# A change to a kernel

A Trainium2 kernel in raw Bass. Each change is traced through the code before it is run; then its result is given, and at the end why.

## The inputs

From the reference program:

~~~python
D_MODEL = 1024
BATCH = 1
SEQ = 256
DEPTH = 2
N_HEADS = 16
N_KV_GROUPS = 2
HEADS_PER_GROUP = N_HEADS // N_KV_GROUPS
HEAD_DIM = 64
N_KV_PARTS = 6
N_BRANCH = 3
L_CMP = 32
STRIDE_CMP = 16
L_SLC = 64
N_SEL = 16
WINDOW = 512
Q_CHUNK = 64
CONV_WIDTH = 31
FFN_HIDDEN = -(-(8 * D_MODEL) // (3 * 256)) * 256
EPS = 1e-6
NEG = -1e30
FORCE = 1e9
DEPTH_2 = 1
N_MEM = 256
D_MIX = D_MODEL
ML_HEADS = 4
ML_DH = D_MIX // 2 // ML_HEADS
ML_W = ML_HEADS * ML_DH
ML_CHUNK = 64
CONV_W = 4
FX_HEADS = 8
FX_DH = (D_MIX - ML_W) // FX_HEADS
FX_W = FX_HEADS * FX_DH
Q_BLOCK = 128
X_HEADS = 4
X_DH = D_MODEL // X_HEADS
D_FF = 4 * D_MODEL
IN_SIZES = (2 * ML_W, ML_W, ML_W, ML_HEADS, ML_HEADS, FX_W, FX_W, FX_W, FX_HEADS)
IN_COLS = 4 * ML_W + 2 * ML_HEADS + 3 * FX_W + FX_HEADS
_drawn_inputs = setup_inputs
def setup_inputs(seed=0):
    out = dict(first_inputs(seed))
    for name, value in second_inputs(seed + 1).items():
        if name != "x":
            out[name + "_2"] = value
    return out
def setup_inputs(seed=0):
    import zlib
    import numpy as np
    out = dict(_drawn_inputs(seed))
    spreads = {}
    factors = {'a_ln_b': 3.12,
     'cmp_pos_k': 8.0,
     'b_norm': 4.921,
     'ml_conv_b_2': 8.0,
     'ml_b_i_2': 64.0,
     'ml_b_f_2': 34.936,
     'fx_b_f_2': 26.168,
     'ln_x_2': 5.077,
     'ln_mem_2': 3.583}
    for name, (base, spread) in spreads.items():
        noise = np.random.default_rng([zlib.crc32(name.encode()), seed]).standard_normal(out[name].shape)
        drawn = base * np.exp(spread * noise) if base else spread * noise
        out[name] = __import__('jax').numpy.asarray(drawn.astype(out[name].dtype))
    for name, factor in factors.items():
        out[name] = (out[name] * factor).astype(out[name].dtype)
    return out
~~~

## The kernel

This version passes the check below. Parts that the changes do not touch are left out, as marked.

~~~python
from contextlib import ExitStack
import concourse.bass as bass
from concourse import mybir
F32 = mybir.dt.float32
F32R = mybir.dt.float32r
ACT = mybir.ActivationFunctionType
ALU = mybir.AluOpType
AX = mybir.AxisListType
P = 128
S, D = 256, 1024
TT = S // P
KT = D // P
EPS = 1e-6
# ... lines 14 to 17 left out
FT = F // P
HEADS, GROUPS, DH = 16, 2, 64
NCMP = 15
# ... lines 21 to 24 left out
RAWS, SPLITS = 4, 3
# ... lines 26 to 28 left out
XKV_BANK = [4, 5, 0, 1, 2, 3, 4, 5]
# ... lines 30 to 32 left out
CONV, FFN0, NSA, FFN1, MID, IN2, MEM, CROSS, FF, LAST = range(10)
def build_kernel(nc, a, out):
    col, n = {}, 0
    for name, rows in VECS:
        col[name] = n
# ... lines 38 to 40 left out
    with ctx:
        def sb(name, shape, dt=F32):
            return ctx.enter_context(nc.sbuf_tensor(name, shape, dt))
        def halves(name, shape):
            return sb(name + "_hi", shape, F32R), sb(name + "_lo", shape, F32R)
        def sem(name):
            return ctx.enter_context(nc.semaphore(name))
# ... lines 48 to 50 left out
        scaled = sb("scaled", [P, TT, D])
        xn = halves("xn", [P, KT, S])
# ... lines 53 to 55 left out
        PAD = TAPS - 1
# ... lines 57 to 63 left out
        ident = sb("ident", [P, P])
        ones = sb("ones", [P, P])
        mean_w = sb("mean_w", [P, P])
        vecT = sb("vecT", [P, P])
# ... lines 68 to 75 left out
        soft = sb("soft", [P, 2, 800])
        softf = soft[:, :, :].rearrange("p a b -> p (a b)")
        pt = sb("pt", [P, 2, 1024])
# ... lines 79 to 84 stand in the diff
        hid = sb("hid", [P, 2, NCMP])
        kcmp = sb("kcmp", [P, GROUPS, NCMP])
        vcmp = sb("vcmp", [NCMP, GROUPS * DH])
# ... lines 88 to 95 left out
        bank = [ctx.enter_context(nc.psum_tensor(f"bank{i}", [P, 512], F32)) for i in range(8)]
# ... lines 97 to 115 left out
        memraw = actf[:, 0:2048].rearrange("p (t n) -> p t n", t=TT)
# ... lines 117 to 126 left out
        vecs_loaded = sem("vecs_loaded")
        vecs_loaded_pool = sem("vecs_loaded_pool")
        small_loaded = sem("small_loaded")
# ... lines 130 to 136 stand in the diff
        conv_link = sem("conv_link")
        conv_dve = sem("conv_dve")
        silu_hi = sem("silu_hi")
# ... lines 140 to 144 left out
        consts_built = sem("consts_built")
        bias_built = sem("bias_built")
        h_ready = sem("h_ready")
# ... lines 148 to 154 stand in the diff
        out_ready = sem("out_ready")
        pre_turned = sem("pre_turned")
        pre_copied = sem("pre_copied")
        up_done = sem("up_done")
        gate_act = sem("gate_act")
        glu_done = sem("glu_done")
# ... lines 161 to 212 left out
        def chunk(stage, parts, by=None, to_split=True, cols=SLOT):
# ... lines 214 to 222 left out
        def wide(stage, w, start, width, by=None):
# ... lines 224 to 238 left out
        UP0 = {"pw1": 0, "ffn0": KT, "ffn1": KT + FT, "ff": KT + 2 * FT}
# ... lines 240 to 242 left out
        def ffn_chunks(which, acc):
            stage, w, down = f"ffn{which}", a["ffn_w_in"][which], a["ffn_w_out"][which]
# ... lines 245 to 294 left out
            def through(c):
                while at[0] <= min(c, len(chunks) - 1):
                    if is_split[at[0]]:
                        emit(at[0], nth[at[0]])
                    at[0] += 1
            return through
        stage_before = {FFN0: "pw2", NSA: "ffn0_out", FFN1: "b_out", MID: "ffn1_out", CROSS: "out2",
                        FF: "xo", LAST: "ff_out"}
        def last_before(k):
            return chunk_of[stage_before[k]][-1]
        turning = [CONV, FFN0, NSA, FFN1, IN2, MEM, CROSS, FF]
        gains = {CONV: [("a_norm", 0)], FFN0: [("ffn_norm", 0)], NSA: [("kv_norm", 0), ("b_norm", 0)],
                 FFN1: [("ffn_norm", 8)], IN2: [("ln1_2", 0)], MEM: [("ln_mem_2", 0)],
                 CROSS: [("ln_x_2", 0)], FF: [("ln2_2", 0)]}
        xn_before, n = {}, 0
        for k in turning:
            xn_before[k] = n
            n += 4 * len(gains[k])
        h_order = [FFN0, NSA, FFN1, MID, IN2, CROSS, FF, LAST]
# ... lines 314 to 321 stand in the diff
            return [(t, c) for c in range(2) for t in range(TT)]
        def tok(t):
            return slice(P * t, P * t + P)
# ... lines 325 to 338 left out
        def _(sp):
# ... lines 340 to 342 left out
            for c, parts in enumerate(chunks):
                if c >= RAWS:
                    last = c - RAWS
                    if is_split[last]:
                        sp.wait_ge(split_lo, nth[last] + 1)
                    else:
                        sp.wait_ge(*freed[last])
# ... lines 350 to 357 left out
        def _(pool):
            for dst, src in pool_loads:
                pool.dma_start(dst, src).then_inc(vecs_loaded_pool, 16)
            nc.gpsimd.memset(ident[:, :], 0.0).then_inc(pool_step, 1)
            nc.gpsimd.memset(nhalf[:, :], -0.5).then_inc(pool_step, 1)
            nc.gpsimd.memset(mean_w[:, :], 1.0 / D).then_inc(pool_step, 1)
# ... lines 364 to 374 left out
            nc.gpsimd.affine_select(out=ident[:, :], in_=ident[:, :], compare_op=ALU.not_equal, fill=1.0,
                                    base=0, pattern=[[-1, P]], channel_multiplier=1).then_inc(consts_built, 1)
            def mask(m, pattern, base, step):
                nc.gpsimd.affine_select(out=m, in_=m, compare_op=ALU.is_ge, fill=NEG, base=base,
                                        pattern=pattern, channel_multiplier=step).then_inc(consts_built, 1)
# ... lines 380 to 385 left out
            nc.gpsimd.affine_select(out=valid[:, :], in_=valid[:, :], compare_op=ALU.is_ge, fill=0.0,
                                    base=-31, pattern=[[0, 1]], channel_multiplier=1).then_inc(consts_built, 1)
            def root(k):
# ... lines 389 to 396 stand in the diff
            for k in (CONV, FFN0):
                root(k)
            pool.wait_ge(h_ready, h_count(FFN0, 1))
            pool.wait_ge(consts_built, 9)
            for i in range(HEADS):
                slope = 2.0 ** (-8.0 * (i + 1) / HEADS)
                nc.gpsimd.tensor_scalar(biases[:, i, 0:3 * P], dist8[:, :], slope, None, ALU.mult)
                nc.gpsimd.tensor_scalar(biases[:, i, 3 * P:3 * P + 32],
                                        dist8c[:, :, :].rearrange("p a b -> p (a b)"), slope, None,
                                        ALU.mult).then_inc(bias_built, 1)
# ... lines 407 to 409 left out
            nc.gpsimd.tensor_scalar(den[:, 4, :], den[:, 3, :], 1.0 / MLD, EPS, ALU.mult,
                                    ALU.add).then_inc(ml_ms, 1)
# ... lines 412 to 416 left out
        def _(sc):
            for dst, src in act_loads:
                sc.dma_start(dst, src).then_inc(vecs_loaded, 16)
# ... lines 420 to 426 left out
            sc.dma_start(gain_row[:, :], a["final_norm"].rearrange("(a n) -> a n", a=1)
                         .broadcast_to([P, D])).then_inc(gains_loaded, 16)
            sc.dma_start(gain_ml[:, :], a["ml_norm_2"].broadcast_to([P, MLH * MLD])).then_inc(gains_loaded, 16)
            def split(c, m):
                sc.wait_ge(raw_loaded[c % RAWS], loads_through(c))
                if m >= SPLITS:
                    sc.wait_ge(*freed[of_split[m - SPLITS]])
                n = used_cols[c]
# ... lines 435 to 463 stand in the diff
                    sc.wait_ge(diag_used, g - NDIAG + 1)
                for q in range(m):
                    j = TAPG * (g % 4) + q
                    x = nc.scalar.activation(diag[:, g % NDIAG, q, :], ident[:, :], ACT.Copy,
                                             scale=tapT[:, ft, j:j + 1])
                x.then_inc(diag_built, 1)
            for ft in range(KT):
                through(chunk_of["pw1"][ft] + 2)
                sc.wait_ge(up_done, ft + 1)
                if ft >= 4:
                    sc.wait_ge(glu_done, ft - 3)
# ... lines 475 to 480 left out
            for ft in range(CONV_DVE, KT):
# ... lines 482 to 486 left out
                nc.scalar.activation(v[:, ft, :], bank[4 + n][:, 0:S], ACT.Identity,
                                     bias=vecT[:, col["a_dw_b"] + ft:col["a_dw_b"] + ft + 1]).then_inc(conv_out, 1)
            for j in range(2):
                sc.wait_ge(centred, j + 1)
                nc.scalar.activation(actf[:, D * j:D * j + D], vf[:, D * j:D * j + D],
                                     ACT.Square).then_inc(squared, 1)
            sc.wait_ge(rstd_row, 1)
            nc.scalar.activation(softf[:, 0:S], softf[:, 0:S], ACT.Sqrt).then_inc(std_ready, 1)
            for ft in range(KT):
                sc.wait_ge(normed, ft // 4 + 1)
                nc.scalar.activation(v[:, ft, :], v[:, ft, :], ACT.Silu,
                                     bias=vecT[:, col["a_ln_b"] + ft:col["a_ln_b"] + ft + 1],
                                     scale=vecT[:, col["a_ln_g"] + ft:col["a_ln_g"] + ft + 1]
                                     ).then_inc(silu_ready, 1)
            def ffn_act(which):
                stage = f"ffn{which}"
# ... lines 503 to 546 left out
            def nsa_evac(i):
# ... lines 548 to 551 left out
                nc.scalar.activation(pt[0:NCMP, i % 2, 768 + P:1024], bank[5][0:NCMP, 384:512],
                                     ACT.Copy).then_inc(pt_act, 1)
            def out_hi(pv, dst, src):
                sc.wait_ge(pv_done, pv)
                nc.scalar.activation(dst, src, ACT.Copy).then_inc(o_hi, 1)
# ... lines 557 to 567 left out
            sc.dma_start(memraw, mem_src).then_inc(mem_loaded, 16)
            h_squares(FFN1)
            take_hi(FFN1)
            ffn_act(1)
            h_squares(MID)
            h_squares(IN2)
# ... lines 574 to 583 stand in the diff
                nc.scalar.activation(u[:, 2 * b:2 * b + 2, PAD:PAD + S],
                                     bank[b][:, :].rearrange("p (f t) -> p f t", f=2),
                                     ACT.Copy).then_inc(in2_act, 1)
            through(chunk_of["ml_v"][1] + 2)
            for ft in range(KT):
# ... lines 589 to 594 left out
            for b in range(4):
                through(chunk_of["fx_q"][0] + b + 2)
                sc.wait_ge(in2_done, 7 + b)
                nc.scalar.activation(qTf[:, 512 * b:512 * b + 512], bank[b][:, :], ACT.Copy).then_inc(in2_act, 1)
# ... lines 599 to 605 left out
            for b in range(8):
                through((chunk_of["xkv_k"][b] if b < 4 else chunk_of["xkv_v"][2 * (b // 2) - 3]) + 2)
                sc.wait_ge(xkv_done, b + 1)
                dst = memk[:, 2 * b:2 * b + 2, :].rearrange("p f t -> p (f t)") if b < 4 else \
                    memv[:, b % 2, 512 * (b // 2 - 2):512 * (b // 2 - 2) + 512]
                nc.scalar.activation(dst, bank[XKV_BANK[b]][:, :], ACT.Copy).then_inc(xkv_act, 1)
# ... lines 612 to 685 left out
            for g in range(D_FF // S):
# ... lines 687 to 691 left out
                sc.wait_ge(glu_done, n + 1)
                if g >= 2:
                    sc.wait_ge(*freed[chunk_of["ff_out"][g - 2]])
                nc.scalar.activation(ffa[0][:, 2 * (g % 2):2 * (g % 2) + 2, :].rearrange("p f t -> p (f t)"),
                                     ptf[:, 512 * (g % 4):512 * (g % 4) + 512], ACT.Copy).then_inc(ffa_hi, 1)
            h_squares(LAST)
        @block.vector
        def _(ve):
# ... lines 700 to 704 left out
            def less_hi(dst, src, hi):
                return nc.vector.tensor_tensor(dst, src, hi.bitcast(F32), ALU.subtract)
            def split(c, m):
                ve.wait_ge(split_hi, m + 1)
# ... lines 709 to 748 stand in the diff
                    if c == 1:
# ... lines 750 to 756 stand in the diff
            nc.vector.tensor_copy(tapT[:, :, :].rearrange("p k c -> p (k c)"),
                                  bank[5][:, 0:KT * (TAPS + TAPS2)]).then_inc(pre_copied, 1)
# ... lines 759 to 765 stand in the diff
                ve.wait_ge(gate_act, ft + 1)
                b = col["a_pw1_b"] + ft
                nc.vector.scalar_tensor_tensor(
                    out=u[:, ft, PAD:PAD + S], in0=bank[ft % 4][:, 0:S], scalar=vecT[:, b:b + 1],
                    in1=softf[:, S * (ft % 4):S * (ft % 4) + S], op0=ALU.add, op1=ALU.mult).then_inc(glu_done, 1)
# ... lines 771 to 774 left out
            ve.wait_ge(glu_done, 2)
            taps_before = 0
            for fts in ((0, 1), (2, 3), (4,)):
                for j in range(TAPS):
                    if j % 4 == 3 and tasks:
                        tasks.pop(0)()
                    for f, ft in enumerate(fts):
                        tap, dst, src = tapT[:, ft, j:j + 1], v[:, ft, :], u[:, ft, j:j + S]
                        b = col["a_dw_b"] + ft
                        if j == 0:
                            ve.wait_ge(glu_done, ft + 1)
# ... lines 786 to 795 left out
            for j in range(2):
                part = v[:, 4 * j:4 * j + 4, :]
                nc.vector.tensor_tensor(part, part, bank[0][:, 0:S].unsqueeze(1).broadcast_to([P, 4, S]),
                                        ALU.subtract).then_inc(centred, 1)
            ve.wait_ge(stat_done, 2)
            nc.vector.tensor_scalar(softf[:, 0:S], bank[1][:, 0:S], EPS, None, ALU.add).then_inc(rstd_row, 1)
            ve.wait_ge(std_ready, 1)
            link(nc.vector.reciprocal(softf[:, S:2 * S], softf[:, 0:S]))
            for j in range(2):
                part = v[:, 4 * j:4 * j + 4, :]
                nc.vector.tensor_tensor(part, part, softf[:, S:2 * S].unsqueeze(1).broadcast_to([P, 4, S]),
                                        ALU.mult).then_inc(normed, 1)
            for g in range(4):
                ve.wait_ge(silu_ready, 2 * g + 2)
                part = (slice(None), slice(2 * g, 2 * g + 2))
                nc.vector.tensor_copy(xn[0][part], v[part]).then_inc(silu_hi, 1)
                ve.wait_ge(silu_hi, g + 1)
# ... lines 813 to 821 stand in the diff
                    through(chunk_of[stage + "_in"][ft] + 2)
                    n, b = UP0[stage] + ft, slice(S * (ft % 4), S * (ft % 4) + S)
                    ve.wait_ge(gate_act, n + 1)
                    nc.vector.tensor_tensor(ptf[:, b], bank[ft % 4][:, S:2 * S], softf[:, b],
                                            ALU.mult).then_inc(glu_done, 1)
                    ve.wait_ge(ffa_hi, FT * which + ft + 1)
                    less_hi(ffa[1][:, ft % 4, :], ptf[:, b], ffa[0][:, ft % 4, :]).then_inc(ffa_ready, 1)
# ... lines 829 to 832 left out
            for b in range(2):
                kv = bank[4][:, S * b:S * b + S].rearrange("p (n l) -> p l n", l=16)
                for part in range(2):
                    ls = slice(16 * part, 16 * part + 16)
                    nc.vector.tensor_tensor(window[:, b, ls, :], kv[:, :, part:part + NCMP],
                                            posT[:, b, ls].unsqueeze(2).broadcast_to([P, 16, NCMP]),
                                            ALU.add).then_inc(window_ready, 1)
# ... lines 840 to 853 left out
            def nsa_shift(i):
# ... lines 855 to 858 left out
                for n, piece in enumerate(NSA_PIECES):
                    t, branch = n // 3, n % 3
                    if branch == 0:
                        src, bias = bank[i % 2][:, piece], biases[:, i, 3 * P + 16 * t:3 * P + 16 * t + NCMP]
                    elif t == 0:
                        src, bias = bank[i % 2][:, piece], biases[:, i, 0:P]
                    else:
                        src, bias = bank[2 + i % 2][:, S * (branch - 1):S * branch], biases[:, i, P:3 * P]
                    x = nc.vector.tensor_tensor_reduce(out=soft[:, i % 2, piece], in0=src, in1=bias,
                                                       scale=-DH ** -0.5, scalar=3e38, op0=ALU.add, op1=ALU.min,
# ... lines 869 to 887 left out
            def nsa_out(ft):
                ve.wait_ge(o_hi, ft + 1)
                less_hi(xn[1][:, ft, :], bank[6 + ft % 2][:, 0:S], xn[0][:, ft, :]).then_inc(o_ready, 1)
            nsa_shift(0)
            through(chunk_of["gates"][0] + 3)
            for i in range(HEADS):
                if i + 1 < HEADS:
# ... lines 895 to 916 stand in the diff
                ve.wait_ge(in2_act, 2 * group + 2)
                for j in range(TAPS2):
                    for f in range(4):
                        ft = 4 * group + f
                        src = u[:, ft, PAD - TAPS2 + 1 + j:PAD - TAPS2 + 1 + j + S]
# ... lines 922 to 925 left out
                        else:
                            ve.wait_ge(dve_link, before + 12 * group + 4 * (j - 1) + f + 1)
# ... lines 928 to 1020 left out
            def fx_shift(i):
# ... lines 1022 to 1026 left out
                nc.vector.tensor_tensor_reduce(out=s[:, 0:P], in0=b[:, 0:P], in1=causal[:, 0:P],
                                               scale=-DH ** -0.5, scalar=3e38, op0=ALU.add, op1=ALU.min,
                                               accum_out=nmax[:, i % 2, 0:1])
                nc.vector.tensor_tensor_reduce(out=s[:, P:3 * P], in0=b[:, P:3 * P], in1=causal[:, P:3 * P],
                                               scale=-DH ** -0.5, scalar=3e38, op0=ALU.add, op1=ALU.min,
                                               accum_out=nmax[:, i % 2, 1:2]).then_inc(shifted, 1)
            def row_weigh(n, i, pieces):
                ve.wait_ge(exp_done, n + 1)
                link(nc.vector.reciprocal(coef[:, i % 2, 0:2], rsum[:, i % 2, 0:2]))
                for t, piece in enumerate(pieces):
                    x = nc.vector.tensor_scalar(soft[:, i % 2, piece], soft[:, i % 2, piece],
                                                coef[:, i % 2, t:t + 1], None, ALU.mult)
                x.then_inc(weighed, 1)
            def fx_out(j):
                ve.wait_ge(o_hi, HEADS // 2 + j + 1)
                less_hi(xn[1][:, 4 + j, :], bank[1 + 2 * (j % 2)][:, 0:S], xn[0][:, 4 + j, :]).then_inc(o_ready, 1)
            fx_shift(0)
            for i in range(FXH):
# ... lines 1045 to 1051 stand in the diff
                    nc.vector.tensor_reduce(den[:, 3, :], mlsq, AX.X, ALU.add).then_inc(ml_sq, 1)
                if i == 4:
                    ve.wait_ge(ml_rstd, 1)
                    link(nc.vector.tensor_tensor(num[:, :, 0:MLD], num[:, :, 0:MLD],
                                                 den[:, 5, :].unsqueeze(2).broadcast_to([P, 8, MLD]), ALU.mult))
                    for t in range(TT):
                        nc.vector.tensor_tensor(numv[:, t, :, 0:MLD], numv[:, t, :, 0:MLD],
                                                mlo[:, t, :].rearrange("p (h c) -> p h c", h=MLH),
                                                ALU.mult).then_inc(ml_out, 1)
            fx_out(FXH // 2 - 1)
            for t in range(TT):
                ve.wait_ge(o_hi, HEADS // 2 + FXH // 2 + t + 1)
                less_hi(xn[1][:, 0:MLH, tok(t)], bank[4 + t][:, :].rearrange("p (h c) -> p h c", h=MLH),
                        xn[0][:, 0:MLH, tok(t)]).then_inc(ml_ready, 1)
            norm(CROSS)
            through(chunk_of["xo"][2])
            def x_shift(i):
# ... lines 1069 to 1071 left out
                nc.vector.tensor_scalar(nmax[:, i % 2, 2:4], nmax[:, i % 2, 0:2], XSCALE, None,
                                        ALU.mult).then_inc(shifted, 1)
            def x_out(i):
                ve.wait_ge(o_hi, HEADS // 2 + FXH // 2 + TT + i + 1)
                less_hi(xn[1][:, 2 * i:2 * i + 2, :].rearrange("p f t -> p (f t)"), bank[i][:, :],
                        xn[0][:, 2 * i:2 * i + 2, :].rearrange("p f t -> p (f t)")).then_inc(o_ready, 1)
# ... lines 1078 to 1099 left out
            for t in range(TT):
                ve.wait_ge(rstd_ready, TT * LAST + t + 1)
                nc.vector.scalar_tensor_tensor(out=scaled[:, t, :], in0=h[:, t, :],
                                               scalar=rstd[:, TT * LAST + t:TT * LAST + t + 1], in1=gain_row[:, :],
                                               op0=ALU.mult, op1=ALU.mult).then_inc(out_ready, 1)
        @block.tensor
        def _(te):
            mm = nc.tensor.matmul
# ... lines 1108 to 1119 left out
            def mm3(dst, left, right, start, stop):
                mm(dst, left[0], right[0], start=start, stop=False)
                mm(dst, left[0], right[1], start=False, stop=False)
                return mm(dst, left[1], right[0], start=False, stop=stop)
# ... lines 1124 to 1141 stand in the diff
            def tokens(dst, w, cols, t, k0=0, k1=KT, first=True):
                for kt in range(k0, k1):
# ... lines 1144 to 1155 stand in the diff
                    c, w = weights(stage, n + half, 4)
                    for t, b in enumerate((b0, b1)):
                        x = tokens(bank[b][:, :], w, ALL, t, 4 * half, 4 * half + 4)
                        if half and each:
                            x.then_inc(each, 1)
                    if not (half and each):
                        used(c, x)
            def residual_product(stage, bias=False, ready=None):
                for col_half in range(2):
                    for half in range(2):
                        c, w = weights(stage, 2 * col_half + half, 4)
                        if col_half == 0 and ready:
                            te.wait_ge(*ready[half])
                        for t in range(TT):
                            dst = bank[4 + 2 * t + col_half][:, :]
# ... lines 1171 to 1178 left out
            def down(stage, g, count, ready):
                c, w = weights(stage, g, 2)
                te.wait_ge(ffa_ready, ready)
                for t in range(TT):
                    for half in range(2):
                        for q in range(2):
                            kt = 2 * g + q
# ... lines 1186 to 1192 left out
            te.wait_ge(consts_built, 1)
# ... lines 1194 to 1196 left out
            nc.tensor.transpose(bank[4][:, 0:P], vecs, ident[:, :]).then_inc(pre_turned, 1)
            m = TAPS + TAPS2
            for k in range(KT):
                x = nc.tensor.transpose(bank[5][:, m * k:m * k + m], taps[:, P * k:P * k + P], ident[0:m, 0:m])
            x.then_inc(pre_turned, 1)
# ... lines 1202 to 1210 stand in the diff
                    x.then_inc(stat_done, 1)
            for ft in range(CONV_DVE, KT):
                n = ft - CONV_DVE
                te.wait_ge(glu_done, ft + 1)
# ... lines 1215 to 1223 left out
            te.wait_ge(glu_done, KT)
# ... lines 1225 to 1231 left out
            for ft in range(KT):
                te.wait_ge(squared, ft // 4 + 1)
                x = mm(bank[1][:, 0:S], mean_w[:, :], actf[:, S * ft:S * ft + S], start=ft == 0, stop=ft == KT - 1)
            x.then_inc(stat_done, 1)
            te.wait_ge(small_loaded, 16 * 8)
            residual_product("pw2", bias=True, ready=[(silu_lo, 2), (silu_lo, 4)])
# ... lines 1238 to 1255 stand in the diff
                for t in range(TT):
                    x = tokens(bank[6][:, S * t + P * n:S * t + P * n + P], w, slice(P, 2 * P), t)
                used(c, x)
            te.wait_ge(window_ready, 4)
            for b in range(2):
                c, w = weights("phi", b, 1)
                w = w[:, :].rearrange("p (l e) -> p l e", e=DH)
                for g in range(GROUPS):
                    half = slice(DH * g, DH * g + DH)
                    for l in range(32):
# ... lines 1266 to 1274 stand in the diff
            used(c, x)
            te.wait_ge(kv_act, 3)
            te.wait_ge(small_loaded, 16 * 8)
            te.wait_ge(kv_dve, 3)
            for g in range(GROUPS):
                half = slice(DH * g, DH * g + DH)
# ... lines 1281 to 1309 left out
            def nsa_pv(i):
# ... lines 1311 to 1315 left out
                dst = bank[6 + ft % 2][DH * (i % 2):DH * (i % 2) + DH, 0:S]
# ... lines 1317 to 1320 left out
                mm(dst, vcmp[:, d], pt[0:NCMP, i % 2, 768:1024], start=False, stop=True).then_inc(pv_done, 1)
# ... lines 1322 to 1330 left out
                nsa_pv(i)
            te.wait_ge(o_ready, HEADS // 2)
# ... lines 1333 to 1341 stand in the diff
                feature_pair("fx_q" if b < 2 else "fx_k", b % 2, b, (in2_act, b + 1))
            te.wait_ge(in2_dve, 2)
            by_token("fx_v", 0, 4, 5)
            te.wait_ge(in2_act, 6)
            c, w = weights("rows", 0, KT)
            for t in range(TT):
# ... lines 1348 to 1363 stand in the diff
                by_token("xkv_v", 2 * half, XKV_BANK[4 + 2 * half], XKV_BANK[5 + 2 * half], each=xkv_done)
            te.wait_ge(rows_done, 3)
            for b, r in enumerate((1, 2)):
                for t in range(TT):
                    x = nc.tensor.transpose(bank[7][:, 16 * b + 8 * t:16 * b + 8 * t + 8], row[:, r, tok(t)],
                                            ident[0:FXH, 0:FXH])
# ... lines 1370 to 1372 left out
            def mlstm_score(i):
# ... lines 1374 to 1378 left out
                mm(s[:, S:3 * P], v[:, 4 + i, P:S], v[:, i, P:S], start=True, stop=True).then_inc(ml_score, 1)
            def mlstm_pv(i):
# ... lines 1381 to 1383 left out
                dst, p = bank[4 + i % 2], pt[:, i % 2, :]
                mm(dst[:, 0:MLV], p[:, 0:P], mlv[:, 0, i, :], start=True, stop=True)
                mm(dst[:, MLV:2 * MLV], p[:, P:S], mlv[:, 0, i, :], start=True, stop=False)
                mm(dst[:, MLV:2 * MLV], p[:, S:3 * P], mlv[:, 1, i, :], start=False, stop=True).then_inc(ml_num, 1)
            te.wait_ge(xkv_act, 8)
            te.wait_ge(qk_ready, KT)
# ... lines 1390 to 1419 left out
            def fx_pv(i):
# ... lines 1421 to 1424 left out
                dst = bank[1 + 2 * (j % 2)][DH * (i % 2):DH * (i % 2) + DH, :]
                d = slice(DH * i, DH * i + DH)
                mm(dst[:, 0:S], fxv[:, 0, d], pt[:, i % 2, 0:S], start=True, stop=False)
                mm(dst[:, P:S], fxv[:, 1, d], pt[:, i % 2, S:3 * P], start=False, stop=True).then_inc(pv_done, 1)
# ... lines 1429 to 1436 left out
            for t in range(TT):
                for i in range(MLH):
                    x = nc.tensor.transpose(bank[4 + t][:, P * i:P * i + P], num[:, MLH * t + i, 0:MLD], ident[:, :])
                x.then_inc(ml_turned, 1)
            te.wait_ge(ml_ready, TT)
# ... lines 1442 to 1450 stand in the diff
                for t in range(TT):
                    for k in range(2):
                        x = mm(bank[4 + i % 2][:, S * t:S * t + S], qT[:, 2 * i + k, tok(t)],
# ... lines 1454 to 1479 left out
                    x_score(i + 2)
                x_pv(i)
# ... lines 1482 to 1491 stand in the diff
        "kv_norm", "w_kv", "cmp_pos_k", "cmp_pos_v", "phi_k_w1", "phi_k_w2", "phi_v_w1", "phi_v_w2", "b_norm",
        "b_w_in", "b_w_out", "ffn_norm", "ffn_w_in", "ffn_w_out", "final_norm", "mem_2", "ln1_2", "w_in_2",
# ... lines 1494 to 1508 left out
~~~

## The check

Each version is built for the chip and then run in the instruction-level simulator with its race detector on. The run must end, and the outputs must be finite and agree with the reference within bounds. A version can fail by a data race, a semaphore race, a deadlock, NaN or inf, wrong values, a read of memory that it has not written, or a refusal by the build. The simulator fills memory that was never written with NaN and refuses most reads of bytes that still belong to an earlier tile.

## Change 1, to the kernel above

~~~diff
--- before.py
+++ after.py
@@ -79,6 +79,7 @@
         ptf = pt[:, :, :].rearrange("p a b -> p (a b)")
         ssq = sb("ssq", [P, 20])
         msq = sb("msq", [P, 20])
+        root_diag = sb("root_diag", [P, TT, P])
         rstd = sb("rstd", [P, 20])
         gates = sb("gates", [P, TT, 48])
         phi2 = sb("phi2", [P, 2, DH])
@@ -130,7 +131,6 @@
         mem_loaded = sem("mem_loaded")
         gains_loaded = sem("gains_loaded")
         last_gain_loaded = sem("last_gain_loaded")
-        taken = sem("taken")
         xn_hi = sem("xn_hi")
         ffa_hi = sem("ffa_hi")
         ffa_ready = sem("ffa_ready")
@@ -148,7 +148,7 @@
         ss_ready = sem("ss_ready")
         ms_ready = sem("ms_ready")
         rstd_ready = sem("rstd_ready")
-        scaled_ready = sem("scaled_ready")
+        root_diag_ready = sem("root_diag_ready")
         turned = sem("turned")
         xn_ready = sem("xn_ready")
         acc_done = sem("acc_done")
@@ -314,8 +314,6 @@
         residuals = [FFN0, NSA, FFN1, MID, CROSS, FF, LAST]
         def h_count(k, t):
             return TT * h_order.index(k) + t + 1
-        def xn_count(k, which=0):
-            return xn_before[k] + 4 * (which + 1)
         def ends(k):
             if k in (NSA, MID, LAST):
                 return [(t, c) for t in range(TT) for c in range(2)]
@@ -389,8 +387,8 @@
                 for t in range(TT):
                     c = TT * k + t
                     pool.wait_ge(ss_ready, c + 1)
-                    nc.gpsimd.tensor_scalar(msq[:, c:c + 1], ssq[:, c:c + 1], 1.0 / D, EPS,
-                                            ALU.mult, ALU.add).then_inc(ms_ready, 1)
+                    nc.gpsimd.tensor_scalar(msq[:, c:c + 1], ssq[:, c:c + 1], EPS, None,
+                                            ALU.add).then_inc(ms_ready, 1)
                     pool.wait_ge(ms_ready, c + 1)
                     nc.gpsimd.tensor_tensor(rstd[:, c:c + 1], msq[:, c:c + 1], nhalf[:, 0:1],
                                             ALU.pow).then_inc(rstd_ready, 1)
@@ -435,29 +433,43 @@
                 nc.scalar.activation(split_slot[m % SPLITS][0][:, 0:n], raw[c % RAWS][:, 0:n],
                                      ACT.Copy).then_inc(split_hi, 1)
             through = splitter(split)
-            def squares(k, src, ready):
+            def squares(k, src, ready, between=None):
+                idx = turning.index(k) if k in turning else None
+                def diagonal(t):
+                    if idx:
+                        sc.wait_ge(turned, 4 * idx)
+                    sc.wait_ge(rstd_ready, TT * k + t + 1)
+                    nc.scalar.activation(root_diag[:, t, :], ident[:, :], ACT.Copy,
+                                         scale=rstd[:, TT * k + t:TT * k + t + 1]).then_inc(root_diag_ready, 1)
                 for t in range(TT):
                     ready(t)
-                    nc.scalar.activation(scaled[:, t, :], src[:, t, :], ACT.Square,
+                    nc.scalar.activation(scaled[:, t, :], src[:, t, :], ACT.Square, scale=D ** -0.5,
                                          accum_out=ssq[:, TT * k + t:TT * k + t + 1]).then_inc(ss_ready, 1)
+                    if t == 0 and between:
+                        between()
+                    if idx is not None:
+                        diagonal(t)
             def h_squares(k):
-                if k in stage_before:
-                    through(last_before(k) + 2)
-                squares(k, h, lambda t: sc.wait_ge(h_ready, h_count(k, t)))
-                if k in stage_before:
+                squares(k, h, lambda t: sc.wait_ge(h_ready, h_count(k, t)),
+                        (lambda: through(last_before(k) + 2)) if k in stage_before else None)
+            def take_hi(k, which=0):
+                name, off = gains[k][which]
+                for n in range(4):
+                    if which == 0:
+                        sc.wait_ge(turned, 4 * turning.index(k) + n + 1)
+                    for kt in (2 * n, 2 * n + 1):
+                        g = col[name] + off + kt
+                        x = nc.scalar.activation(xn[0][:, kt, :], bank[n][:, S * (kt % 2):S * (kt % 2) + S], ACT.Copy,
+                                                 scale=vecT[:, g:g + 1])
+                    x.then_inc(xn_hi, 1)
+                if k in stage_before and which == 0:
                     through(last_before(k) + 3)
-            def take_hi(k, which=0):
-                for n in range(4):
-                    t, half = n // 2, n % 2
-                    sc.wait_ge(taken, xn_before[k] + 4 * which + n + 1)
-                    nc.scalar.activation(xn[0][:, 4 * half:4 * half + 4, tok(t)],
-                                         ptf[:, 512 * n:512 * n + 512].rearrange("p (k c) -> p k c", k=4),
-                                         ACT.Copy).then_inc(xn_hi, 1)
+            sc.wait_ge(consts_built, 1)
             squares(CONV, h, lambda t: sc.wait_ge(x_loaded[t], 16))
-            through(2)
+            through(0)
+            sc.wait_ge(pre_copied, 1)
             take_hi(CONV)
             sc.wait_ge(pre_copied, 3)
-            sc.wait_ge(consts_built, 1)
             def diagonals(g):
                 ft, m = CONV_DVE + g // 4, min(TAPG, TAPS - TAPG * (g % 4))
                 if g >= NDIAG:
@@ -574,10 +586,8 @@
             sc.dma_start(gain_row[:, :], a["ln_f_2"].rearrange("(a n) -> a n", a=1)
                          .broadcast_to([P, D])).then_inc(last_gain_loaded, 16)
             take_hi(IN2)
-            def memory_ready(t):
-                sc.wait_ge(mem_loaded, 16)
-                sc.wait_ge(turned, 4 * turning.index(IN2) + 4)
-            squares(MEM, memraw, memory_ready)
+            through(last_before(MID) + 3)
+            squares(MEM, memraw, lambda t: sc.wait_ge(mem_loaded, 16))
             for b in range(4):
                 through(chunk_of["ml_qk"][b] + 2)
                 sc.wait_ge(in2_done, b + 1)
@@ -709,40 +719,21 @@
                 n, (hi, lo) = used_cols[c], split_slot[m % SPLITS]
                 less_hi(lo[:, 0:n], raw[c % RAWS][:, 0:n], hi[:, 0:n]).then_inc(split_lo, 1)
             through = splitter(split)
-            def scale(k, src):
-                for t in range(TT):
-                    ve.wait_ge(rstd_ready, TT * k + t + 1)
-                    nc.vector.tensor_scalar(scaled[:, t, :], src[:, t, :], rstd[:, TT * k + t:TT * k + t + 1],
-                                            None, ALU.mult).then_inc(scaled_ready, 1)
             def take(k, which=0):
-                idx = turning.index(k)
                 name, off = gains[k][which]
-                g0, n0 = col[name] + off, xn_before[k] + 4 * which
-                def product(n):
-                    g = g0 + 4 * (n % 2)
-                    ve.wait_ge(turned, 4 * idx + n + 1)
-                    nc.vector.tensor_tensor(ptf[:, 512 * n:512 * n + 512].rearrange("p (k c) -> p k c", k=4),
-                                            bank[n][:, :].rearrange("p (k c) -> p k c", k=4),
-                                            vecT[:, g:g + 4].unsqueeze(2).broadcast_to([P, 4, P]),
-                                            ALU.mult).then_inc(taken, 1)
-                def lo(n):
-                    t, half = n // 2, n % 2
-                    piece = (slice(None), slice(4 * half, 4 * half + 4), tok(t))
-                    ve.wait_ge(xn_hi, n0 + n + 1)
-                    less_hi(xn[1][piece], ptf[:, 512 * n:512 * n + 512].rearrange("p (k c) -> p k c", k=4),
-                            xn[0][piece]).then_inc(xn_ready, 1)
-                product(0)
                 for n in range(4):
-                    if n + 1 < 4:
-                        product(n + 1)
-                    lo(n)
+                    ve.wait_ge(xn_hi, xn_before[k] + 4 * which + n + 1)
+                    for kt in (2 * n, 2 * n + 1):
+                        g = col[name] + off + kt
+                        x = nc.vector.scalar_tensor_tensor(
+                            out=xn[1][:, kt, :], in0=bank[n][:, S * (kt % 2):S * (kt % 2) + S],
+                            scalar=vecT[:, g:g + 1], in1=xn[0][:, kt, :].bitcast(F32),
+                            op0=ALU.mult, op1=ALU.subtract)
+                    x.then_inc(xn_ready, 1)
             def add(k):
                 last = last_before(k)
-                wide_order = ends(k)[1][0] == 1
-                through(last + 1 if wide_order else last + 2)
+                through(last + 1)
                 for n, (t, c) in enumerate(ends(k)):
-                    if n == 2:
-                        through(last + 2)
                     ve.wait_ge(acc_done, 4 * residuals.index(k) + n + 1)
                     part = h[:, t, 512 * c:512 * c + 512]
                     x = nc.vector.tensor_tensor(part, part, bank[4 + 2 * t + c][:, :], ALU.add)
@@ -750,7 +741,6 @@
                         x.then_inc(h_ready, 1)
             nc.vector.memset(gate_bias[:, :], 0.0).then_inc(pads_zero, 1)
             nc.vector.memset(u[:, :, 0:PAD], 0.0).then_inc(pads_zero, 1)
-            scale(CONV, h)
             ve.wait_ge(pre_turned, 1)
             nc.vector.tensor_copy(vecT[:, :], bank[4][:, 0:P]).then_inc(pre_copied, 1)
             ve.wait_ge(pre_turned, 2)
@@ -759,7 +749,7 @@
             ve.wait_ge(pre_turned, 3)
             nc.vector.tensor_copy(posT[:, :, :].rearrange("p b l -> p (b l)"), bank[6][:, 0:64]).then_inc(pre_copied, 1)
             ve.wait_ge(pre_copied, 3)
-            through(2)
+            through(0)
             take(CONV)
             def glu_pw1(ft):
                 through(chunk_of["pw1"][ft] + 2)
@@ -813,9 +803,9 @@
                 less_hi(xn[1][part], v[part], xn[0][part]).then_inc(silu_lo, 1)
             def norm(k):
                 add(k)
-                scale(k, h)
+                through(last_before(k) + 2)
+                take(k)
                 through(last_before(k) + 3)
-                take(k)
             def glu(which):
                 stage = f"ffn{which}"
                 for ft in range(FT):
@@ -895,22 +885,21 @@
                     nsa_shift(i + 1)
                 nsa_weigh(i)
                 nsa_evac(i)
-                if i % 2 == 0 and i:
+                if i % 2 and i > 1:
                     nsa_out(i // 2 - 1)
             nsa_out(HEADS // 2 - 1)
             norm(FFN1)
             glu(1)
             add(MID)
+            through(last_before(MID) + 2)
             ve.wait_ge(gains_loaded, 32)
             for t in range(TT):
                 ve.wait_ge(rstd_ready, TT * MID + t + 1)
                 nc.vector.scalar_tensor_tensor(out=h[:, t, :], in0=h[:, t, :],
                                                scalar=rstd[:, TT * MID + t:TT * MID + t + 1], in1=gain_row[:, :],
                                                op0=ALU.mult, op1=ALU.mult).then_inc(h_ready, 1)
-            scale(IN2, h)
+            take(IN2)
             through(last_before(MID) + 3)
-            take(IN2)
-            scale(MEM, memraw)
             before = links[0]
             for group in range(2):
                 through(chunk_of["ml_qk"][2 * group + 1] + 2)
@@ -1045,7 +1034,7 @@
                 if i + 1 < FXH:
                     fx_shift(i + 1)
                 row_weigh(HEADS + i, i, (slice(0, P), slice(P, 3 * P)))
-                if i % 2 == 0 and i:
+                if i % 2 and i > 1:
                     fx_out(i // 2 - 1)
                 if i == 1:
                     ve.wait_ge(act_link, 4)
@@ -1124,18 +1113,19 @@
             def part(pair, *index):
                 return [x[index] for x in pair]
             ALL = slice(None)
-            def turn(k):
+            def turn(k, src=h):
                 idx = turning.index(k)
                 for t in range(TT):
-                    te.wait_ge(scaled_ready, TT * idx + t + 1)
-                    for half in range(2):
-                        for q in range(4):
-                            x = nc.tensor.transpose(bank[2 * t + half][:, P * q:P * q + P],
-                                                    scaled[:, t, P * (4 * half + q):P * (4 * half + q) + P],
-                                                    ident[:, :])
-                        x.then_inc(turned, 1)
-            def features(dst, w, c0):
+                    te.wait_ge(root_diag_ready, TT * idx + t + 1)
+                    for kt in range(KT):
+                        x = mm(bank[kt // 2][:, S * (kt % 2) + P * t:S * (kt % 2) + P * t + P],
+                               src[:, t, P * kt:P * kt + P], root_diag[:, t, :], start=True, stop=True)
+                        if t == TT - 1 and kt % 2:
+                            x.then_inc(turned, 1)
+            def features(dst, w, c0, ready=None):
                 for kt in range(KT):
+                    if ready is not None and kt % 2 == 0:
+                        te.wait_ge(xn_ready, ready + kt // 2 + 1)
                     x = mm3(dst, part(w, ALL, kt, slice(c0, c0 + P)), part(xn, ALL, kt, ALL),
                             kt == 0, kt == KT - 1)
                 return x
@@ -1144,12 +1134,12 @@
                     x = mm3(dst, part(xn, ALL, kt, tok(t)), part(w, ALL, kt - k0, cols),
                             kt == 0 and first, kt == KT - 1)
                 return x
-            def feature_pair(stage, n, b, before=None):
+            def feature_pair(stage, n, b, before=None, ready=None):
                 c, w = weights(stage, n, KT)
                 if before:
                     te.wait_ge(*before)
                 for j in range(2):
-                    x = features(bank[b][:, S * j:S * j + S], w, P * j)
+                    x = features(bank[b][:, S * j:S * j + S], w, P * j, ready if j == 0 else None)
                 used(c, x)
             def by_token(stage, n, b0, b1, each=None):
                 for half in range(2):
@@ -1202,9 +1192,9 @@
             for b in range(2):
                 x = nc.tensor.transpose(bank[6][:, 32 * b:32 * b + 32], pos[:, P * b:P * b + P], ident[0:32, 0:32])
             x.then_inc(pre_turned, 1)
-            te.wait_ge(xn_ready, xn_count(CONV))
             for ft in range(KT):
-                feature_pair("pw1", ft, ft % 4, (glu_done, ft - 3) if ft >= 4 else None)
+                feature_pair("pw1", ft, ft % 4, (glu_done, ft - 3) if ft >= 4 else None,
+                             xn_before[CONV] if ft == 0 else None)
             def mean(ft, dst, src, stage):
                 x = mm(dst, mean_w[:, :], src, start=ft == 0, stop=ft == KT - 1)
                 if ft == KT - 1:
@@ -1238,18 +1228,17 @@
             def ffn(k, which):
                 stage = f"ffn{which}"
                 turn(k)
-                te.wait_ge(xn_ready, xn_count(k))
                 for g in range(FC + 1):
                     if g < FC:
                         for ft in (2 * g, 2 * g + 1):
                             feature_pair(stage + "_in", ft, ft % 4,
-                                         (glu_done, UP0[stage] + ft - 3) if ft >= 4 else None)
+                                         (glu_done, UP0[stage] + ft - 3) if ft >= 4 else None,
+                                         xn_before[k] if ft == 0 else None)
                     if g:
                         down(stage + "_out", g - 1, FT, FT * which + 2 * g)
             ffn(FFN0, 0)
             turn(NSA)
-            te.wait_ge(xn_ready, xn_count(NSA, 0))
-            feature_pair("kv", 0, 4)
+            feature_pair("kv", 0, 4, ready=xn_before[NSA])
             for n in range(2):
                 c, w = weights("kv", 1 + n, KT)
                 features(bank[5][:, S * n:S * n + S], w, 0)
@@ -1266,9 +1255,8 @@
                         x = mm(bank[7][half, 16 * b:16 * b + NCMP], w[half, l, :], window[half, b, l, :],
                                start=l == 0, stop=l == 31)
                 used(c, x)
-            te.wait_ge(xn_ready, xn_count(NSA, 1))
             for b in range(4):
-                feature_pair("q", b, b)
+                feature_pair("q", b, b, ready=xn_before[NSA] + 4 if b == 0 else None)
             c, w = weights("gates", 0, KT)
             for t in range(TT):
                 x = tokens(bank[4][:, 48 * t:48 * t + 48], w, ALL, t)
@@ -1333,9 +1321,8 @@
             residual_product("b_out")
             ffn(FFN1, 1)
             turn(IN2)
-            te.wait_ge(xn_ready, xn_count(IN2))
             for b in range(4):
-                feature_pair("ml_qk", b, b)
+                feature_pair("ml_qk", b, b, ready=xn_before[IN2] if b == 0 else None)
             by_token("ml_v", 0, 4, 5)
             by_token("ml_o", 0, 6, 7)
             for b in range(4):
@@ -1348,16 +1335,15 @@
                 x = tokens(bank[6][:, 16 * t:16 * t + 16], w, ALL, t)
             used(c, x)
             te.wait_ge(in2_act, 10)
-            turn(MEM)
+            turn(MEM, memraw)
             te.wait_ge(gates_copied, 1)
             for dst, c0 in ((bank[6][0:FXH, 0:S], 8), (bank[6][0:FXH, S:2 * S], 4), (bank[7][0:FXH, 0:S], 0)):
                 for t in range(TT):
                     x = nc.tensor.transpose(dst[:, tok(t)], gtok[:, t, c0:c0 + 8], ident[:, :])
             x.then_inc(in2_done, 1)
-            te.wait_ge(xn_ready, xn_count(MEM))
             te.wait_ge(in2_dve, 4)
             for b in range(4):
-                feature_pair("xkv_k", b, XKV_BANK[b])
+                feature_pair("xkv_k", b, XKV_BANK[b], ready=xn_before[MEM] if b == 0 else None)
             for half in range(2):
                 if half:
                     te.wait_ge(xkv_act, 2)
@@ -1442,9 +1428,8 @@
             te.wait_ge(o_ready, HEADS // 2 + FXH // 2)
             residual_product("out2")
             turn(CROSS)
-            te.wait_ge(xn_ready, xn_count(CROSS))
             for b in range(4):
-                feature_pair("xq", b, b)
+                feature_pair("xq", b, b, ready=xn_before[CROSS] if b == 0 else None)
             def x_score(i):
                 if i >= 2:
                     te.wait_ge(exp_done, HEADS + FXH + i - 1)
@@ -1482,10 +1467,10 @@
             te.wait_ge(o_ready, HEADS // 2 + FXH // 2 + XH)
             residual_product("xo")
             turn(FF)
-            te.wait_ge(xn_ready, xn_count(FF))
             for g in range(D_FF // S + 1):
                 if g < D_FF // S:
-                    feature_pair("ff_in", g, g % 4, (glu_done, UP0["ff"] + g - 3) if g >= 4 else None)
+                    feature_pair("ff_in", g, g % 4, (glu_done, UP0["ff"] + g - 3) if g >= 4 else None,
+                                 xn_before[FF] if g == 0 else None)
                 if g:
                     down("ff_out", g - 1, D_FF // P, 2 * FT + g)
 _INS = ["x", "a_norm", "a_pw1_w", "a_pw1_b", "a_dw_w", "a_dw_b", "a_ln_g", "a_ln_b", "a_pw2_w", "a_pw2_b",
~~~

### Trace

1. Hunks in diff order.
- SBUF gains `root_diag` [P, TT, P], 1 KiB per partition.
- Semaphores `taken` and `scaled_ready` go; `root_diag_ready` comes; `xn_count` goes.
- Pool `root`: `msq` = `ssq` + EPS, no 1/D.
- ACT `squares`: scale `D ** -0.5`, a `between` hook, and `diagonal(t)` writing `root_diag`. `h_squares` moves `through(last+2)` behind the t=0 square. `take_hi` reads banks 0-3 directly and gets `through(last+3)` at its end. CONV start: `through(0)`, waits on `consts_built` and `pre_copied` 1.
- ACT at MEM: `through(last_before(MID)+3)`, no `turned` wait in the ready callback.
- VE: `scale` gone, `take` rewritten, `add` only `through(last+1)`, `norm` reordered.
- VE: `nsa_out` and `fx_out` run at odd i.
- PE: `turn` is now a matmul by the diagonal; `features` waits on `xn_ready` per pair of kt.

2. Is the arithmetic right? Square of x/32 summed over 1024 gives the mean square, and Pool adds EPS. `mm(bank, src[:, t, 128 features], root_diag[:, t, :])` gives src.T times diag(rstd), [feature, token]. Token t lands at column S*(kt%2)+P*t of bank kt//2, and `take_hi` reads kt = 2n, 2n+1 from bank n at S*(kt%2). The layouts agree.

3. Are the operands legal? `scalar_tensor_tensor` has one tensor from PSUM (bank n) and one from SBUF (`xn[0]`), within the limit of one PSUM tensor input that the Trainium skill's PSUM page gives for VectorE. Output goes to SBUF. The Copy with a [P,1] scale is already the form of `diagonals`.

4. Do bank accesses collide in `turn` and `take`? `turned` rises at t=1 on kt=1,3,5,7, so at its first increment bank 0 is finished and PE writes bank 1. VE reads bank n only after `xn_hi` n+1, when ACT has moved to bank n+1. The first `feature_pair` writes bank 0 after `xn_ready` +1, when both readers are done with it. Banks 1 to 3 are written only after j=0 has waited for all four counts. Closed for these stages.

5. `take_hi(NSA, 1)` has no wait of its own. Whether ACT has waited for the kv matmuls to finish reading `xn` depends on lines 503-546, left out. Open. Likewise PE now reads `memraw` (`actf[:, 0:2048]`) after `in2_act` 10; its aliases are in lines left out.

6. Is `root_diag` reused safely? For idx > 0 `diagonal` waits `turned >= 4*idx`, so all earlier turns are complete. CONV has idx 0 and no predecessor. `ident` is ready by `consts_built` 1, `vecT` by `pre_copied` 1. Closed.

7. Now the splitters. ACT writes the hi half of each split chunk, VE waits `split_hi` m+1 for the lo half, and PE needs both. ACT's split m >= 3 waits `freed[of_split[m-3]]`. The old `h_squares` ran `through(last+2)` before waiting on `h_ready`. The new one calls `ready(0)`, i.e. `sc.wait_ge(h_ready, h_count(k, 0))`, first, and only then `between()`. Who splits chunks up to last+1 on ACT now?

8. First trip, FFN0. pw1 has 8 chunks (0..7) and pw2 has 4 (8..11), so last = 11. The printed ACT loop `through(chunk_of["pw1"][ft] + 2)` ends at 9. Could an unseen line before the silu loop reach 11? Split 11 (m=11) waits for chunk 8 to be freed. PE uses chunk 8 in `residual_product("pw2", ..., ready=[(silu_lo, 2), ...])`; `silu_lo` comes from VE after `silu_ready`, which ACT's silu loop increments. So ACT cannot pass split 11 before that loop, and the loop is printed whole with no `through`. After it only lines 503-546 could split 11 ahead of `h_squares(FFN0)`.

9. If nothing there does, ACT blocks at `h_ready >= h_count(FFN0, 0)` = 1. `ends(FFN0)` is (0,0),(1,0),(0,1),(1,1); `h_ready` comes with column half c=1, which needs chunks 10 and 11. VE in `add(FFN0)` begins with `through(12)` and waits `split_hi` for a chunk ACT has not split. PE waits for the same chunk. ACT waits for VE, VE for ACT: a cycle. No Pool or DMA increment breaks it, since `h_ready` is raised only by VE.

10. Check a middle trip whose calls are printed: `ffn_act(1)` followed directly by `h_squares(MID)`. PE order at the end of ffn1 is in20, in21, out9, out10, with FT=22. VE's `glu` uses `through(in[ft]+2)`, which ends at in21+2 = out10 = last. If `ffn_act` mirrors that, ACT stops at last too. VE's `add(MID)` then does `through(last+1)`, the first `ml_qk` chunk, consumed by `features` as a hi/lo pair and so split. ACT sits at `h_ready` for MID, t=0, with last+1 not split. The same cycle arises, unless the body of `ffn_act` (left out) runs one further.

11. The last trip, LAST: the ff loop would end at in15+2 = out15 = last, and `through` clamps at `len(chunks) - 1`, so nothing more is needed. That stage would run, but it lies after the stop.

12. Does `take_hi`'s trailing `through(last_before(k)+3)` help? It is issued after `h_squares(k)` and reaches three chunks into stage k, far from the end of the next stage. For FFN0 the preceding take is CONV, which is not in `stage_before`. It does not help.

13. Remaining places. `nsa_out` at odd i > 1: i=3 gives 0, i=15 gives 6, then the final call gives 7; every ft is covered once. `fx_out` gives 0, 1, 2 at i=3, 5, 7 and 3 at the end. PE's matching waits are partly left out.

14. Weighing. The arithmetic, layout and bank hand-over hold. Two possible races (step 5) rest on unseen lines. The moved `through` leaves ACT waiting for `h_ready` before splitting chunks that PE and VE need to produce it. The first occurrence is at FFN0 on every schedule, unless an unseen `through` stands between the silu loop and `h_squares(FFN0)`; the old helper made such a line unnecessary. The forecast is a deadlock.

Verdict before the run: it deadlocks (chance of passing: 13 in 100).

### Result

The version deadlocked.

~~~text
DeadlockException: Deadlock detected!
simulate(): machine quiescent with 58 timeline(s) still parked — deadlock:
  core 0 I-2495: parked on SemWait { wait: SyncWait { sync_type: semaphore, id: 104, ant_name: Some("split_hi"), wait_mode: sem_ge_imm, wait_value: Some(12), wait_reg: None }, receive_overhead_ns: 7 }
  core 0 I-4532: parked on SemWait { wait: SyncWait { sync_type: semaphore, id: 105, ant_name: Some("split_lo"), wait_mode: sem_ge_imm, wait_value: Some(12), wait_reg: None }, receive_overhead_ns: 29 }
[cut]
~~~

## Trying a fix

Step 9 found this. The two printed waits, `split_hi` 12 and `split_lo` 12, are chunk 11 of pw2, unsplit while ACT waits on `h_ready`; the rest is cut. ACT must reach `last + 1`, where `add` starts, before that wait. `h_squares` serves step 10's trip too.

~~~diff
--- before.py
+++ after.py
@@ -451,4 +451,6 @@
                         diagonal(t)
             def h_squares(k):
+                if k in stage_before:
+                    through(last_before(k) + 1)
                 squares(k, h, lambda t: sc.wait_ge(h_ready, h_count(k, t)),
                         (lambda: through(last_before(k) + 2)) if k in stage_before else None)
~~~

ACT now splits chunks 11 and 12 before it waits on `h_ready`. Split 12 needs chunk 9 freed, which the first column half of pw2 does without `h_ready`, so the cycle is gone at FFN0, and likely at every other residual stage. `last + 2` stays in `between`. No count or space changes. The remaining risk is a race hidden so far: `take_hi(NSA, 1)` against the kv matmuls, or PE's late read of `memraw`; both rest on left-out lines. Chance of passing: 62 in 100.

The patched version passed the check.

The run confirms that the stop is gone and that no race or wrong value lay behind it in the simulator; the patched version was not run on a chip. The patch cures the fault. It gives up part of the change: the splits through `last + 1` stand ahead of the `h_ready` wait again, while `last + 2` stays in `between`. MID's trip was not tested alone.

## Why change 1 failed

An in-order engine must issue, before it waits on a result, each of its own steps which that result needs. For `h_ready` these include ACT's hi splits of the residual product's chunks, and of the one chunk more that `add` asks for first. Before the change, `through(last_before(k) + 2)` ahead of `squares` supplied them. A chip would hang too: the hang page of the Trainium skill names unsatisfiable semaphore waits as a cause.

The trace in hindsight. The forecast was right, and steps 7 to 9 decided it. Steps 8 and 9 depended on lines 503-546 holding no split that reaches chunk 11 ahead of `h_squares(FFN0)`; the result bears that out. Step 10 assumes split calls inside left-out loops, and the failing run never got there. Step 5's doubts about `take_hi(NSA, 1)` and the aliases of `memraw` rest on left-out lines; the patched version has the same code there and the race detector raised nothing, which settles them for the simulator only.

To carry over. When a producer's prefetch or split call is moved behind a wait on a result, list the chunks that the result itself consumes and check that the same in-order engine has issued all of them, plus any its partner asks for first, before that wait.
